# A change to a kernel

A Trainium2 kernel in Tile for eight cores. Each change is traced through the code before it is run; then its result is given, and at the end why.

## The inputs

From the reference program:

~~~python
D_MODEL = 1024
BATCH = 1
SEQ = 256
DEPTH = 2
CHUNK = 64
QBLK = 128
N_ATTN_HEADS = 8
ATTN_HEAD_DIM = 64
N_IDX_HEADS = 8
IDX_HEAD_DIM = 64
TOPK_MAX = 256
N_GLA_HEADS = 4
GLA_HEAD_K = 64
GLA_HEAD_V = 128
GLA_GATE_RANK = 16
GLA_GATE_TAU = 16.0
D_FF = 2816
PLE_DIM = 256
EPS = 1e-6
ATTN_W = N_ATTN_HEADS * ATTN_HEAD_DIM
IDX_Q_W = N_IDX_HEADS * IDX_HEAD_DIM
GLA_K_W = N_GLA_HEADS * GLA_HEAD_K
GLA_V_W = N_GLA_HEADS * GLA_HEAD_V
SPLIT_SIZES = (ATTN_W, ATTN_W, ATTN_W, IDX_Q_W, IDX_HEAD_DIM, N_IDX_HEADS,
               GLA_K_W, GLA_K_W, GLA_V_W, GLA_V_W, GLA_GATE_RANK, D_MODEL, D_MODEL)
W_IN = 5720
kernel_name = "hybrid_dsa_gla_macaron_ple"
_drawn_inputs = setup_float32
def setup_float32(seed: int = 0) -> dict:
    key = jax.random.key(0)
    ks = jax.random.split(key, 24)
    nrm = lambda k, shape, fan: jax.random.normal(k, shape, jnp.float32) * (fan ** -0.5)
    gain = lambda k, shape: 1.0 + 0.01 * jax.random.normal(k, shape, jnp.float32)
    L = DEPTH
    return {
        "x": jax.random.normal(ks[0], (BATCH, SEQ, D_MODEL), jnp.float32),
        "p": jax.random.normal(ks[1], (DEPTH, BATCH, SEQ, PLE_DIM), jnp.float32),
        "w_in": nrm(ks[2], (L, D_MODEL, W_IN), D_MODEL),
        "gla_gate_w2": nrm(ks[3], (L, GLA_GATE_RANK, GLA_K_W), GLA_GATE_RANK),
        "gla_gate_b": 0.1 * jax.random.normal(ks[4], (L, GLA_K_W), jnp.float32),
        "gla_norm": gain(ks[5], (L, GLA_HEAD_V)),
        "w_branch_a": nrm(ks[6], (L, ATTN_W, D_MODEL), ATTN_W),
        "w_branch_b": nrm(ks[7], (L, GLA_V_W, D_MODEL), GLA_V_W),
        "w_out": nrm(ks[8], (L, D_MODEL, D_MODEL), D_MODEL),
        "norm_ff1": gain(ks[9], (L, D_MODEL)),
        "norm_mix": gain(ks[10], (L, D_MODEL)),
        "norm_ff2": gain(ks[11], (L, D_MODEL)),
        "norm_ple": gain(ks[12], (L, D_MODEL)),
        "ff1_w_gate": nrm(ks[13], (L, D_MODEL, D_FF), D_MODEL),
        "ff1_w_up": nrm(ks[14], (L, D_MODEL, D_FF), D_MODEL),
        "ff1_w_down": nrm(ks[15], (L, D_FF, D_MODEL), D_FF),
        "ff2_w_gate": nrm(ks[16], (L, D_MODEL, D_FF), D_MODEL),
        "ff2_w_up": nrm(ks[17], (L, D_MODEL, D_FF), D_MODEL),
        "ff2_w_down": nrm(ks[18], (L, D_FF, D_MODEL), D_FF),
        "ple_w_proj": nrm(ks[19], (L, PLE_DIM, D_MODEL), PLE_DIM),
        "ple_w_gate": nrm(ks[20], (L, D_MODEL, D_MODEL), D_MODEL),
        "norm_final": gain(ks[21], (D_MODEL,)),
    }
def setup_float32(seed=0):
    import zlib
    import numpy as np
    out = dict(_drawn_inputs(seed))
    spreads = {}
    factors = {'gla_gate_b': 3.043,
     'gla_norm': 8.0,
     'norm_ff1': 4.909,
     'norm_mix': 3.511,
     'norm_ff2': 8.0,
     'norm_ple': 8.0,
     'norm_final': 5.49}
    for name, (base, spread) in spreads.items():
        noise = np.random.default_rng([zlib.crc32(name.encode()), seed]).standard_normal(out[name].shape)
        drawn = base * np.exp(spread * noise) if base else spread * noise
        out[name] = __import__('jax').numpy.asarray(drawn.astype(out[name].dtype))
    for name, factor in factors.items():
        out[name] = (out[name] * factor).astype(out[name].dtype)
    return out
def setup_inputs():
    return {k: jnp.asarray(v).astype(jnp.bfloat16) for k, v in setup_float32(0).items()}
~~~

## The kernel

This version passes the check below. Parts that the changes do not touch are left out, as marked.

~~~python
import ml_dtypes
import numpy as np
import concourse.bass as bass
from concourse import mybir
BF = mybir.dt.bfloat16
FP = mybir.dt.float16
F32 = mybir.dt.float32
I32 = mybir.dt.int32
AF = mybir.ActivationFunctionType
OP = mybir.AluOpType
AX = mybir.AxisListType
G = [list(range(8))]
ALL = ("core_a", "core_b", "hbm")
L, S, D, R8, NR = 2, 256, 1024, 8, 32
FT = D // 128
DFF = 352
KT = ((0, 128), (128, 128), (256, 96))
EPS = 1e-6
NEG = -1.0e30
INADM = -2.0e30
O_AQ, O_AK, O_AV, O_IQ, O_IK, O_IW = 0, 512, 1024, 1536, 2048, 2112
O_GQ, O_GK, O_GV, O_GR, O_GA, O_MA, O_MB = 2120, 2376, 2632, 3144, 3656, 3672, 4696
# ... lines 23 to 42 left out
    same = (s // 64) == (t // 64)
# ... lines 44 to 62 left out
def kernel(tc, ins, outs):
# ... lines 64 to 72 left out
    with tc.sbuf_pool(name="const", bufs=1) as cp, tc.sbuf_pool(name="wts", bufs=2) as wp, \
            tc.sbuf_pool(name="act", bufs=1) as ap, tc.psum_pool(name="ps", bufs=7) as pp, tc.psum_pool(name="wps", bufs=1) as wpp:
        def ps(name):
            return pp.tile([128, 512], F32, name=name, tag="ps")
        def T(shape, dt, name, bufs=None):
            return ap.tile(shape, dt, name=name, tag=name, **({"bufs": bufs} if bufs else {}))
        xrow = cp.tile([32, D], BF, name="xrow")
        nc.sync.dma_start(out=xrow[:], in_=ins["x"][0, :, :])
        idb = cp.tile([128, 128], BF, name="idb")
        nc.scalar.dma_start(out=idb[:], in_=d_idb[:, :])
        NV = 4 * L + 1
        grow1 = cp.tile([L * 8, 128], BF, name="grow1")
# ... lines 85 to 88 left out
        def want(key, shape, bufs, parts):
            def alloc():
                if key not in Wt:
                    Wt[key] = wp.tile(shape, BF, name=key[0] + "_t", tag=key[0] if key[0] not in ("g1", "g2") else "g", bufs=bufs)
                return Wt[key]
            for cost, fn in parts:
                queue.append((cost, key, alloc, fn))
        def pump(anchor, us):
            while queue and us > 0:
                cost, _, alloc, fn = queue.pop(0)
                last[0] = anchor
                us -= cost
                t = alloc()
                for d in fn(t):
                    if anchor is not None:
                        tc.add_manual_dep(d.ins, anchor.ins.name, mybir.DependencyInfo(
                            mybir.DependencyClass.Sync, mybir.DependencyReason.DATA), reason="pace")
        last = [None]
        def W(key):
            while any(q[1] == key for q in queue):
                pump(last[0], 0.01)
            return Wt[key]
        def kp(ap_):
            return ap_.rearrange("(k p) f -> p k f", p=128)
        def ff_gu(l, f):
            def half(nm, off, k0):
                def fn(t):
                    return [nc.sync.dma_start(out=t[:, k0:k0 + 4, off:off + DFF],
                                              in_=kp(ins[f"{f}_w_{nm}"][l, :, :])[:, k0:k0 + 4, :])]
                return fn
            want(("gu", l, f), [128, 8, 2 * DFF], 3,
                 [(1.1, half("gate", 0, 0)), (1.1, half("gate", 0, 4)), (1.1, half("up", DFF, 0)), (1.1, half("up", DFF, 4))])
        def ff_dn(l, f):
            src = ins[f"{f}_w_down"]
            want(("dn", l, f), [128, 3, D], 2, [
                (1.5, lambda t: [nc.sync.dma_start(out=t[:, 0:2, :], in_=src[l, 0:256, :].rearrange("(k p) f -> p k f", p=128))]),
                (0.6, lambda t: [nc.sync.dma_start(out=t[0:96, 2, :], in_=src[l, 256:352, :])])])
        def mix_idx(l):
            w = ins["w_in"]
            want(("wik", l), [128, 8, 136], 2, [(2.2, lambda t: [
                nc.sync.dma_start(out=t[:, :, 0:64], in_=kp(w[l, :, O_IK:O_IK + 64])),
                nc.sync.dma_start(out=t[:, :, 64:136], in_=kp(w[l, :, O_IK:O_IK + 72]))])])
            want(("wiq", l), [128, 8, 512], 2, [(3.2, lambda t: [
                nc.sync.dma_start(out=t[:], in_=kp(w[l, :, O_IQ:O_IQ + 512]))])])
        def mix_own(l):
            w = ins["w_in"]
            def cols(off, n, at, mul=None):
                m = n if mul is None else mul
                def fn(t):
                    return [nc.sync.dma_start(out=t[:, :, at:at + n], in_=kp(w[l, :, bass.ds(off, n)]))]
                return fn
# ... lines 140 to 148 left out
        def mix_out(l):
            want(("wbr", l), [128, 8, 128], 2, [(1.5, lambda t: [
                nc.sync.dma_start(out=t[0:64, :, :], in_=ins["w_branch_a"][l, :, :].rearrange("(r p) f -> p r f", p=64)),
                nc.sync.dma_start(out=t[64:128, :, :], in_=ins["w_branch_b"][l, :, :].rearrange("(r p) f -> p r f", p=64))])])
            want(("wo", l), [128, D], 2, [(0.8, lambda t: [nc.sync.dma_start(out=t[:], in_=ins["w_out"][l, :, :])])])
        def ple(l):
            want(("pw", l), [128, 2, D], 1, [(1.5, lambda t: [
                nc.sync.dma_start(out=t[:], in_=kp(ins["ple_w_proj"][l, :, :]))])])
            want(("pg", l), [128, 8, D], 1, [
                (1.5, (lambda k: lambda t: [nc.sync.dma_start(out=t[:, k:k + 2, :], in_=kp(ins["ple_w_gate"][l, :, :])[:, k:k + 2, :])])(k))
                for k in (0, 2, 4, 6)])
# ... lines 160 to 169 left out
        epst = cp.tile([128, 1], F32, name="epst")
        nc.vector.memset(epst[:], EPS)
        mhalf = cp.tile([128, 2], F32, name="mhalf")
        nc.gpsimd.memset(mhalf[:], -0.5)
        pwarm = wpp.tile([128, 512], F32, name="pwarm")
        onesw = cp.tile([128, 512], BF, name="onesw")
        nc.vector.memset(onesw[:], 1.0 / D)
        onesm = onesw[:, 0:128]
        nrow = cp.tile([32, 128], BF, name="nrow")
        nc.vector.memset(nrow[:], 0.0)
        w2 = cp.tile([33, L, 64], BF, name="w2")
        nc.vector.memset(w2[:], 0.0)
        grow2 = cp.tile([(NV - L) * 8, 128], BF, name="grow2")
# ... lines 183 to 189 left out
        id16 = cp.tile([128, 128], FP, name="id16")
        idf = cp.tile([128, 128], F32, name="idf")
        c16 = cp.tile([128, 2, 512], FP, name="c16")
        c32 = cp.tile([128, 304], F32, name="c32")
        adm = cp.tile([32, 256], BF, name="adm")
        gaT = cp.tile([33, S], FP, name="gaT")
        nc.gpsimd.memset(gaT[:], 0.0)
        nc.gpsimd.memset(gaT[32:33, :], 1.0)
        prow = cp.tile([32, L, 256], BF, name="prow")
        sel16 = cp.tile([128, 32], FP, name="sel16")
        gnT = cp.tile([128, 32], F32, name="gnT")
        pT = cp.tile([128, 2 * L, NR], BF, name="pT")
        causal2, bmask = c32[:, 0:256], c32[:, 288:304]
        def late_loads(anchor):
            pump(anchor, 2.0)
            dep(nc.sync.dma_start(out=id16[:], in_=d_id[:, :]), anchor)
            dep(nc.sync.dma_start(out=c16[:], in_=d16[:, :].rearrange("p (b f) -> p b f", b=2)), anchor)
            dep(nc.sync.dma_start(out=c32[:], in_=d32[:, :]), anchor)
            dep(nc.sync.dma_start(out=adm[:], in_=dadm[bass.ds(pid, 1), :, :].rearrange("o p f -> (o p) f")), anchor)
            dep(nc.sync.dma_start(out=prow[:], in_=ins["p"][:, 0, :, :].rearrange("l r f -> r l f")), anchor)
        def dep(d, anchor):
            tc.add_manual_dep(d.ins, anchor.ins.name, mybir.DependencyInfo(
                mybir.DependencyClass.Sync, mybir.DependencyReason.DATA), reason="pace")
        with tc.manual_schedule(engines={mybir.EngineType.PE, mybir.EngineType.Activation, mybir.EngineType.DVE, mybir.EngineType.Pool}):
            xps = []
            for j in range(2):
                xp = pp.tile([128, 1024], BF, name="xp", tag="ps")
# ... lines 217 to 219 left out
            gp1 = pp.tile([128, 1024], BF, name="gp", tag="ps")
            nc.tensor.transpose(gp1[:, 0:L * 8], grow1[:], idb[0:L * 8, 0:L * 8])
            gains = cp.tile([128, NV, 8], F32, name="gains")
            nc.vector.tensor_copy(gains[:, 0:L].rearrange("p a b -> p (a b)"), gp1[:, 0:L * 8])
            def setup_gains():
                gp2 = pp.tile([128, 1024], BF, name="gp", tag="ps")
                n2 = (NV - L) * 8
                nc.tensor.transpose(gp2[:, 0:n2], grow2[:], idb[0:n2, 0:n2])
                nc.tensor.transpose(gp2[:, 128:160], nrow[:], idb[0:32, 0:32])
                nc.vector.tensor_copy(gains[:, L:].rearrange("p a b -> p (a b)"), gp2[:, 0:n2])
                nc.vector.tensor_scalar(gnT[:], gp2[:, 128:160], 0.5, None, OP.mult)
            def setup_rest():
                ppp = pp.tile([128, 1024], BF, name="ppp", tag="ps")
                for k in range(2 * L):
                    nc.tensor.transpose(ppp[:, k * NR:(k + 1) * NR], prow[:, k // 2, (k % 2) * 128:(k % 2 + 1) * 128], idb[0:32, 0:32])
                nc.vector.tensor_copy(idf[:], id16[:])
                nc.vector.tensor_copy(sel16[:], c32[:, 256:288])
                nc.vector.tensor_copy(pT[:].rearrange("p a b -> p (a b)"), ppp[:, 0:2 * L * NR])
            XT = [128, 4, NR]
            def flat(t):
                return t[:].rearrange("p a b -> p (a b)")
            def warm(n):
                for _ in range(n):
                    nc.tensor.matmul(pwarm[:], onesm, onesw[:], start=True, stop=True)
            cur = {}
            def scales(gi):
                g2 = T([128, FT, NR], F32, "g2")
                nc.gpsimd.tensor_tensor(g2[:], gains[:, gi].unsqueeze(2).to_broadcast([128, FT, NR]),
                                        cur["rs"][:].unsqueeze(1).to_broadcast([128, FT, NR]), OP.mult)
                cur["g2"] = g2
            def row_scale(xs):
                ss = ps("ss")
                for j in range(2):
                    sq = T(XT, BF, f"sq{j}")
                    nc.scalar.activation(flat(sq), xs[j], AF.Square)
                    for k in range(4):
                        nc.tensor.matmul(ss[:, 0:NR], onesm, sq[:, k, :], start=(j + k == 0), stop=(j * 4 + k == FT - 1))
                ln = T([128, NR], F32, "ln")
                nc.scalar.activation(ln[:], ss[:, 0:NR], AF.Ln, bias=epst[:, 0:1])
                rs = T([128, NR], F32, "rs", 2)
                nc.scalar.activation(rs[:], ln[:], AF.Exp, scale=-0.5)
                return ln, rs
            def inv_scale(ln):
                irs = T([128, NR], F32, "irs", 2)
                nc.scalar.activation(irs[:], ln[:], AF.Exp, scale=0.5)
                return irs
            def norm(ys):
                xg = [T(XT, FP, f"xg{j}") for j in range(2)]
                for j in range(2):
                    nc.vector.tensor_tensor(xg[j][:], ys[j].rearrange("p (a b) -> p a b", b=NR), cur["g2"][:, 4 * j:4 * j + 4], OP.mult)
                ln, rs = row_scale(ys)
                return xg, ln, rs
            def factor(ln, rs):
                f = T([128, NR], F32, "f")
                a = nc.vector.tensor_tensor(f[:], rs[:], cur["irs"][:], OP.mult)
                cur["irs"], cur["rs"] = inv_scale(ln), rs
                return f, a
            def keep(ys):
                xn = []
                for j in range(2):
                    t = T([128, 128], F32, f"x{j}", 2)
                    nc.vector.tensor_copy(t[:], ys[j])
                    xn.append(t)
                return xn
            def reduce_rows(emit, xs, us):
                dst = [T([128, R8, 128], FP, f"red{j}") for j in range(2)]
                srcs = [emit(0), emit(1)]
                with tc.collective(replica_groups=G, shared_outs=[d[:] for d in dst], sems=2) as cc:
                    incs = [cc.remote_dma_broadcast_einops(dst[j][:], srcs[j][0][:].rearrange("p s a b -> p s (a b)"),
                                                           remote_sem=cc.sems[j], rearrange="R p S f -> S p R f") for j in range(2)]
                    for j in range(2):
                        cc.wait_inc(cc.sems[j], incs[j], acquire=[dst[j][:]])
                pump(srcs[1][1], us)
                ys = []
                for j in range(2):
                    y = ps("ysum")
                    nc.tensor.matmul(y[:, 0:128], idf[:], xs[j][:], start=True, stop=False)
                    ys.append(y)
                warm(5)
                for j in range(2):
                    for r in range(R8):
                        nc.tensor.matmul(ys[j][:, 0:128], id16[:], dst[j][:, r, :], start=False, stop=(r == R8 - 1))
                return [y[:, 0:128] for y in ys]
            def evac(dst, pst, f0, nf, scale, eng):
                o = dst[:, :, f0:f0 + nf, :].rearrange("p s k r -> p k s r")
                i = pst[:, 0:nf * 256].rearrange("p (k s r) -> p k s r", k=nf, s=R8)
                for k in range(nf):
                    if eng == "act":
                        a = nc.scalar.activation(o[:, k], i[:, k], AF.Copy, scale=scale)
                    else:
                        a = nc.vector.tensor_scalar(o[:, k], i[:, k], scale, None, OP.mult)
                return a
            GROUPS = (((0, 2, "act"), (2, 2, "dve")), ((0, 2, "act"), (2, 1, "dve"), (3, 1, "act")))
            def partial(j, mm, scale):
                src = T([128, R8, 4, NR], FP, f"asrc{j}")
                psts = [ps("pd") for _ in GROUPS[j]]
                if j == 0:
                    for b in range(2):
                        mm(psts[b][:, 0:256], 2 * b, (0, 1))
                for b, (f0, nf, eng) in enumerate(GROUPS[j]):
                    for kk in range(nf):
                        mm(psts[b][:, kk * 256:(kk + 1) * 256], 4 * j + f0 + kk, (2,) if j == 0 and kk == 0 else (0, 1, 2))
                    a = evac(src, psts[b], f0, nf, scale, eng)
                return src, a
            def v3(t, n=256):
                return t[:, 0:n].rearrange("p (a b) -> p a b", b=NR)
            def ffn(l, f, ys, us, us2, gnext, first=False):
                gu = W(("gu", l, f))
                if first:
                    ln, rs = row_scale(ys)
                    xg = [T(XT, FP, f"xg{j}") for j in range(2)]
                    for j in range(2):
                        xf = T(XT, F32, f"xf{j}")
                        nc.vector.tensor_tensor(xf[:], ys[j].rearrange("p (a b) -> p a b", b=NR),
                                                gains[:, l, 4 * j:4 * j + 4].unsqueeze(2).to_broadcast(XT), OP.mult)
                        fop = nc.vector.tensor_tensor(xg[j][:], xf[:], rs[:].unsqueeze(1).to_broadcast(XT), OP.mult)
                    cur["rs"], cur["irs"] = rs, inv_scale(ln)
                else:
                    xg, ln, rs = norm(ys)
                    fr, fop = factor(ln, rs)
                hT = [T([128, R8, 4, NR], FP, f"hT{j}") for j in range(2)]
                fall = T([128, R8, NR], F32, "fall")
                dst = [t[:].rearrange("p a b c -> p a (b c)") for t in hT] + [fall[:]]
                src = [flat(xg[0]), flat(xg[1])]
                if not first:
                    src.append(fr[:])
                with tc.collective(replica_groups=G, shared_outs=dst[0:len(src)], sems=len(src)) as cc:
                    for j in range(len(src)):
                        inc = cc.remote_dma_broadcast_einops(dst[j], src[j], remote_sem=cc.sems[j], repeat="R p f -> S p R f")
                        cc.wait_inc(cc.sems[j], inc, acquire=[dst[j]])
                if first:
                    late_loads(fop)
                pump(fop, us)
                xs = keep(ys)
                nc.scalar.preload_act_table_set("silu_and_others")
                warm(7)
                if first:
                    setup_gains()
                scales(gnext)
                fa = fall[:].rearrange("p a b -> p (a b)")
                aT = T([128, 3, S], FP, "aT")
                pt = {}
                def mms(w_, c, half):
                    c0, cn = KT[c]
                    if (w_, c) not in pt:
                        pt[w_, c] = ps("pgu")
                    for k in range(4 * half, 4 * half + 4):
                        nc.tensor.matmul(v3(pt[w_, c])[0:cn], gu[:, k, w_ * DFF + c0:w_ * DFF + c0 + cn], hT[k // 4][:, :, k % 4, :],
                                         start=(k == 0), stop=(k == FT - 1))
                def gate(c):
                    cn = KT[c][1]
                    sg = T([128, S], F32, f"sg{c}")
                    if first:
                        nc.scalar.activation(sg[0:cn, :], pt[0, c][0:cn, 0:256], AF.Silu)
                        return sg
                    nc.vector.tensor_tensor(sg[0:cn, :], pt[0, c][0:cn, 0:256], fa[0:cn, :], OP.mult)
                    nc.scalar.activation(sg[0:cn, :], sg[0:cn, :], AF.Silu)
                    nc.vector.tensor_tensor(sg[0:cn, :], sg[0:cn, :], fa[0:cn, :], OP.mult)
                    return sg
                def up(c, sg):
                    cn = KT[c][1]
                    nc.vector.scalar_tensor_tensor(aT[0:cn, c, :], pt[1, c][0:cn, 0:256], 1.0 / 16, sg[0:cn, :], OP.mult, OP.mult)
# ... lines 382 to 398 left out
                def mm(o, ft, cs):
                    for c in cs:
                        cn = KT[c][1]
                        nc.tensor.matmul(o, dn[0:cn, c, ft * 128:(ft + 1) * 128], aT[0:cn, c, :], start=(c == 0), stop=(c == 2))
                if first:
                    setup_rest()
                return reduce_rows(lambda j: partial(j, mm, 8.0), xs, us2)
            H = slice(64, 128)
            def mixer(l, ys):
                mall = T([32, R8, 256], BF, "mall")
                oall = T([128, R8, S], FP, "oall")
                oaall = T([64, R8, S], FP, "oaall")
                hT = [T([128, R8, 4, NR], FP, f"hT{j}") for j in range(2)]
                ik = T([128, R8, NR], F32, "ik")
                dst = [hT[0][:].rearrange("p a b c -> p a (b c)"), ik[:], hT[1][:].rearrange("p a b c -> p a (b c)"),
                       mall[:], oall[H], oaall[:]]
                with tc.collective(replica_groups=G, shared_outs=dst, sems=6) as cc:
                    def send(i, src):
                        inc = cc.remote_dma_broadcast_einops(dst[i], src, remote_sem=cc.sems[i], repeat="R p f -> S p R f")
                        cc.wait_inc(cc.sems[i], inc, acquire=[dst[i]])
                    fin = mixer_body(l, ys, send, hT, ik, mall, oall, oaall)
                return fin()
            def mixer_body(l, ys, send, hT, ik, mall, oall, oaall):
                wik, wiq = W(("wik", l)), W(("wiq", l))
                xg, ln, rs = norm(ys)
                h = lambda k: xg[k // 4][:, k % 4, :]
                hTk = lambda k: hT[k // 4][:, :, k % 4, :]
                ikl = T([128, NR], F32, "ikl")
                pik = ps("pik")
# ... lines 428 to 449 left out
                wsel = T([128, 16], F32, "wsel")
                iwv = T([128, 2], F32, "iwv")
                for j in range(2):
                    nc.vector.scalar_tensor_tensor(wsel[:, 8 * j:8 * j + 8], piw[:, 0:8], 512.0 ** -0.5, bmask[:, 8 * j:8 * j + 8],
                                                   OP.mult, OP.mult, accum_out=iwv[:, j:j + 1])
                wab, wsg = T([128, 1], F32, "wab"), T([128, 1], F32, "wsg")
                selw = T([128, 32], FP, "selw")
                nc.scalar.activation(wab[:], iwv[:, 1:2], AF.Abs)
                nc.scalar.activation(wsg[:], iwv[:, 1:2], AF.Sign)
                nc.vector.tensor_scalar(selw[:], sel16[:], wsg[:, 0:1], None, OP.mult)
                piq = ps("piq")
                for pr in range(4):
                    for k in range(FT):
                        nc.tensor.matmul(piq[:, pr * NR:(pr + 1) * NR], wiq[:, k, pr * 128:(pr + 1) * 128], h(k),
                                         start=(k == 0), stop=(k == FT - 1))
                iq = T([128, 128], F32, "iq")
                nc.scalar.copy(iq[:], piq[:, 0:128])
                warm(2)
                hR = T([128, FT, R8, NR], FP, "hR")
                pga, pq0, pq1 = ps("pga"), ps("pq"), ps("pq")
                def proj(pst, c0, n, ks, m0=0):
                    for k in ks:
                        nc.tensor.matmul(v3(pst)[0:n], win[:, k, c0:c0 + n], hTk(k), start=(k == 0), stop=(k == FT - 1))
# ... lines 473 to 518 left out
                def rows(b):
                    for k in range(FT):
                        nc.tensor.matmul(prw[:, b * 256:(b + 1) * 256], hR[:, k, 4 * b:4 * b + 4, :].rearrange("p a b -> p (a b)"),
                                         win[:, k, 256:512], start=(k == 0), stop=(k == FT - 1))
                rows(0)
                E = T([128, 2, 512], F32, "E")
# ... lines 525 to 531 left out
                def gates(j):
                    for k in range(FT):
                        nc.tensor.matmul(v3(pm[:, j * 256:(j + 1) * 256]), win[:, k, 512 + 128 * j:640 + 128 * j], hTk(k),
                                         start=(k == 0), stop=(k == FT - 1))
# ... lines 536 to 547 left out
                nc.gpsimd.tensor_tensor(qe[H], q2, E[H, :, 0:128], OP.mult)
                nc.gpsimd.tensor_tensor(ke[H], k2, E[H, :, 128:256], OP.mult)
                send(3, msk[:])
                pump(mop, 2.0)
                nc.gpsimd.tensor_tensor(ks[H], k2[:, 0, :], E[H, 0, 384:512], OP.mult)
                nc.gpsimd.tensor_tensor(qs[H], q2[:, 1, :], E[H, 1, 384:512], OP.mult)
                nc.vector.tensor_tensor(qo[H], q2[:, :, 64:128], E[H, :, 320:384], OP.mult)
                nc.vector.tensor_tensor(ko[H], k2[:, :, 0:64], E[H, :, 256:320], OP.mult)
                gates(0)
                warm(2)
                pA = ps("pA")
                for b in range(2):
                    nc.tensor.matmul(pA[:, b * 128:(b + 1) * 128], ke[H, b, :], qe[H, b, :], start=True, stop=True)
                AT = T([128, 2, 128], FP, "AT")
                nc.vector.tensor_tensor(flat(AT), pA[:, 0:256], causal2, OP.mult)
                sgr = T([128, 2, 64], F32, "sgr")
                nc.vector.scalar_tensor_tensor(flat(sgr), flat(thr), 1.0, flat(gr), OP.add, OP.mult)
                warm(3)
                pks = pp.tile([128, 1024], FP, name="pks", tag="ps")
# ... lines 567 to 585 left out
                rst = T([128, 2], F32, "rst")
                nc.gpsimd.tensor_scalar(ssq[:], ssq[:], EPS, None, OP.add)
                nc.gpsimd.tensor_tensor(rst[:], ssq[:], mhalf[:], OP.pow)
                ob = T([128, 2, 64], FP, "ob")
                pls = [ps("pl0"), ps("pl1")]
                blk = ((1, 128, 256), (0, 0, 128))
                for b, o, n in blk:
                    nc.tensor.matmul(pls[b][:, 0:n], qT[0:64, b * 128:(b + 1) * 128], kT[0:64, 0:n], start=True, stop=False,
                                     skip_group_check=True)
                warm(3)
                osrc = T([128, S], FP, "osrc")
                thg = T([128, 512], F32, "thg")
                oasrc = T([64, S], FP, "oasrc")
                wbr, wo = W(("wbr", l)), W(("wo", l))
                for b, o, n in blk:
                    for r in range(4):
                        nc.tensor.matmul(pls[b][32 * r:32 * r + 32, 0:n], idb[0:32, 0:32], mall[:, 4 * b + r, 0:n],
                                         start=False, stop=True, tile_position=(0, 32 * r), skip_group_check=True)
                nmx = T([128, 2], F32, "nmx")
                P = T([128, 384], FP, "P")
                sm = T([128, 2], F32, "sm")
                rsm = T([128, 2], F32, "rsm")
                Dg = T([128, 2, 128], FP, "Dg")
                for b, o, n in blk:
                    nc.vector.tensor_reduce(nmx[:, b:b + 1], pls[b][:, 0:n], AX.X, OP.max, negate=True)
                for b in range(2):
                    nc.vector.scalar_tensor_tensor(ob[:, b, :], po[:, b * 128:b * 128 + 64], rst[:, b:b + 1], sgr[:, b, :], OP.mult, OP.mult)
                for b, o, n in blk:
                    nc.scalar.activation(P[:, o:o + n], pls[b][:, 0:n], AF.Exp, bias=nmx[:, b:b + 1], accum_out=sm[:, b:b + 1])
                    nc.vector.reciprocal(rsm[:, b:b + 1], sm[:, b:b + 1])
                    nc.vector.tensor_scalar(Dg[:, b, :], id16[:], rsm[:, b:b + 1], None, OP.mult)
                gates(1)
                pbt = pp.tile([128, 1024], FP, name="pbt", tag="ps")
# ... lines 619 to 623 left out
                PT = T([128, 384], FP, "PT")
# ... lines 625 to 629 left out
                pov0, pov1 = ps("pov0"), ps("pov1")
                nc.tensor.matmul(pov1[0:64, 0:128], v[:, 0, 0:64], PT[:, 128:256], start=True, stop=False)
                nc.tensor.matmul(pov1[0:64, 0:128], v[:, 1, 0:64], PT[:, 256:384], start=False, stop=True)
                nc.vector.tensor_copy(oasrc[:, 128:256], pov1[0:64, 0:128])
                nc.tensor.matmul(pov0[0:64, 0:128], v[:, 0, 0:64], PT[:, 0:128], start=True, stop=True)
                aop = nc.scalar.copy(oasrc[:, 0:128], pov0[0:64, 0:128])
                send(5, oasrc[:])
                nc.scalar.activation(thg[:], pm[:], AF.Tanh, scale=0.5)
                pump(aop, 2.0)
                nc.scalar.preload_act_table_set("natural_log_exp_and_others")
                m1 = [T([128, S], FP, f"m1{j}") for j in range(2)]
                warm(4)
                pyb = ps("pyb")
                for r in range(R8):
                    nc.tensor.matmul(pyb[:, 0:256], wbr[H, r, :], oall[H, r, :], start=(r == 0), stop=(r == R8 - 1))
                nc.vector.scalar_tensor_tensor(m1[1][:], thg[:, 256:512], 1.0, pyb[:, 0:256], OP.add, OP.mult)
# ... lines 646 to 651 left out
                for b in range(4):
                    for kk in range(2):
                        ft = 2 * b + kk
                        nc.tensor.matmul(pds[b][:, kk * 256:(kk + 1) * 256], wo[:, ft * 128:(ft + 1) * 128], m1[1][:],
                                         start=(kk == 0), stop=False, skip_group_check=True)
                def emit(j):
                    for b in (2 * j, 2 * j + 1):
                        for kk in range(2):
                            ft = 2 * b + kk
                            nc.tensor.matmul(pds[b][:, kk * 256:(kk + 1) * 256], wo[:, ft * 128:(ft + 1) * 128], m1[0][:],
                                             start=False, stop=True, skip_group_check=True)
                        a = evac(src[j], pds[b], 2 * (b % 2), 2, 0.5, "act" if b % 2 == 0 else "dve")
                    return src[j], a
                return lambda: reduce_rows(emit, xs, 2.2)
            def ple_stage(l, ys):
                pw, pgw = W(("pw", l)), W(("pg", l))
                hs, ln, rs = norm(ys)
                fr, _ = factor(ln, rs)
                if l + 1 < L:
                    scales(l + 1)
                nc.scalar.preload_act_table_set("silu_and_others")
                ppe = ps("ppe")
                for ft in range(FT):
                    for k in range(2):
                        nc.tensor.matmul(ppe[:, ft * NR:(ft + 1) * NR], pw[:, k, ft * 128:(ft + 1) * 128], pT[:, 2 * l + k, :],
                                         start=(k == 0), stop=(k == 1))
                pe = T([128, 256], F32, "pe")
                nc.scalar.activation(pe[:], ppe[:, 0:256], AF.Copy, scale=0.5)
                xn = []
                for j in range(2):
                    pgt = ps("pgt")
                    for ft in range(4):
                        for k in range(FT):
                            nc.tensor.matmul(pgt[:, ft * NR:(ft + 1) * NR], pgw[:, k, (4 * j + ft) * 128:(4 * j + ft + 1) * 128],
                                             hs[k // 4][:, k % 4, :], start=(k == 0), stop=(k == FT - 1))
                    th = T([128, 128], F32, f"th{j}")
                    nc.vector.tensor_tensor(th[:].rearrange("p (a b) -> p a b", b=NR), v3(pgt, 128),
                                            fr[:].unsqueeze(1).to_broadcast(XT), OP.mult)
                    nc.scalar.activation(th[:], th[:], AF.Tanh, scale=0.5)
                    nc.vector.scalar_tensor_tensor(th[:], th[:], 1.0, pe[:, 128 * j:128 * j + 128], OP.add, OP.mult)
                    t = T([128, 128], F32, f"xn{j}")
                    a = nc.vector.tensor_tensor(t[:], ys[j], th[:], OP.add)
                    xn.append(t)
                nc.scalar.preload_act_table_set("natural_log_exp_and_others")
                return xn
            ys = [t[:, 0:128] for t in xps]
            for l in range(L):
                ys = ffn(l, "ff1", ys, 4.5 if l == 0 else 7.0, 2.2, L + l, first=(l == 0))
                ys = mixer(l, ys)
                ys = ffn(l, "ff2", ys, 7.0, 6.0, 3 * L + l)
                ys = [t[:] for t in ple_stage(l, ys)]
            xgs = []
            sqs = []
            for j in range(2):
                xg = T(XT, F32, f"xg{j}")
                nc.vector.tensor_tensor(xg[:], ys[j].rearrange("p (a b) -> p a b", b=NR),
                                        gains[:, 4 * L, 4 * j:4 * j + 4].unsqueeze(2).to_broadcast(XT), OP.mult)
                xgs.append(xg)
# ... lines 710 to 722 left out
            nc.scalar.activation(rr[:, 0:1], ss[0:32, 0:1], AF.Ln, bias=epst[0:32, 0:1])
            nc.scalar.activation(rr[:, 1:2], rr[:, 0:1], AF.Exp, scale=-0.5)
            orow = T([32, D], BF, "orow")
            oall = wp.tile([32, R8, D], BF, name="ofin", tag="pg", bufs=1)
            nc.scalar.activation(orow[:, 0:512], pfs[0][0:32, :], AF.Copy, scale=rr[:, 1:2])
            nc.vector.tensor_scalar(orow[:, 512:1024], pfs[1][0:32, :], rr[:, 1:2], None, OP.mult)
            with tc.collective(replica_groups=G, shared_outs=[oall[:]], sems=2) as cc:
                incs = [cc.remote_dma_broadcast_einops(oall[:, :, 512 * j:512 * j + 512], orow[:, 512 * j:512 * j + 512],
                                                       remote_sem=cc.sems[j], repeat="R p f -> S p R f") for j in range(2)]
                for j in range(2):
                    cc.wait_inc(cc.sems[j], incs[j], acquire=[oall[:, :, 512 * j:512 * j + 512]])
            for j in range(2):
                nc.sync.dma_start(out=out[0].rearrange("(a r) f -> r a f", r=32)[:, :, 512 * j:512 * j + 512],
                                  in_=oall[:, :, 512 * j:512 * j + 512])
~~~

## The check

Each version is built for the chip and then run in the instruction-level simulator with its race detector on. The run must end, and the outputs must be finite and agree with the reference within bounds. A version can fail by a data race, a semaphore race, a deadlock, NaN or inf, wrong values, a read of memory that it has not written, or a refusal by the build. The simulator fills memory that was never written with NaN and refuses most reads of bytes that still belong to an earlier tile. Tile gives a tile its slot at its first write; tiles of one tag take their slots in the order in which the code first writes them, while other ready work may be reordered; a deadlock over slots is found when the kernel is built. The race detector takes semaphore waits and drains, with what follows from them, as order. Queue order serves between TensorE's matmuls and transposes, except in the row-tile case below; on another engine it does not order a compute instruction's write after an earlier compute instruction's read, whatever the distance. It also counts as data races, when nothing orders them, two engines on one PSUM bank and 32-partition quadrant, reads included; two matmuls from different row tiles of one tiling mode into one bank and quadrant; and two Pool instructions in which different Q7 cores both read or both write the same 16 partitions, the cores being counted from each operand's start partition. A wait on an engine's compute instruction covers its earlier compute instructions. Most reads of SBUF or PSUM bytes last written under another tensor's name are refused, padding included.

## Change 1, to the kernel above

~~~diff
--- before.py
+++ after.py
@@ -281,15 +281,46 @@
                     nc.vector.tensor_copy(t[:], ys[j])
                     xn.append(t)
                 return xn
+            class Block:
+                def __init__(self, tiles, reduce):
+                    self.n = 2 if reduce else 0
+                    self.red = [T([128, R8, 128], FP, f"red{j}", 2) for j in range(self.n)]
+                    self.dst = [t[:] for t in self.red] + tiles
+                    self.cm = tc.collective(replica_groups=G, shared_outs=self.dst, sems=len(self.dst))
+                    self.cc = self.cm.__enter__()
+                def put(self, i, src, **kw):
+                    inc = self.cc.remote_dma_broadcast_einops(self.dst[i], src, remote_sem=self.cc.sems[i], **kw)
+                    self.cc.wait_inc(self.cc.sems[i], inc, acquire=[self.dst[i]])
+                def send(self, i, src):
+                    self.put(self.n + i, src, repeat="R p f -> S p R f")
+                def scatter(self, j, src):
+                    self.put(j, src, rearrange="R p S f -> S p R f")
+                def close(self):
+                    self.cm.__exit__(None, None, None)
+            def ff_bufs():
+                st = {"hT": [T([128, R8, 4, NR], FP, f"hT{j}", 2) for j in range(2)], "fall": T([128, R8, NR], F32, "fall", 2)}
+                return st, [t[:].rearrange("p a b c -> p a (b c)") for t in st["hT"]] + [st["fall"][:]]
+            def mix_bufs():
+                st = {"hT": [T([128, R8, 4, NR], FP, f"hT{j}", 2) for j in range(2)], "ik": T([128, R8, NR], F32, "ik"),
+                      "mall": T([32, R8, 256], BF, "mall"), "oall": T([128, R8, S], FP, "oall"), "oaall": T([64, R8, S], FP, "oaall")}
+                h = [t[:].rearrange("p a b c -> p a (b c)") for t in st["hT"]]
+                return st, [h[0], st["ik"][:], h[1], st["mall"][:], st["oall"][H], st["oaall"][:]]
+            def end_bufs():
+                t = wp.tile([32, R8, D], BF, name="ofin", tag="pg", bufs=1)
+                return {"out": t}, [t[:, :, 512 * j:512 * j + 512] for j in range(2)]
+            H = slice(64, 128)
+            def advance(bufs):
+                cur["blk"].close()
+                cur["st"], tiles = bufs()
+                cur["blk"] = Block(tiles, True)
             def reduce_rows(emit, xs, us):
-                dst = [T([128, R8, 128], FP, f"red{j}") for j in range(2)]
+                blk = cur["blk"]
+                dst = blk.red
                 srcs = [emit(0), emit(1)]
-                with tc.collective(replica_groups=G, shared_outs=[d[:] for d in dst], sems=2) as cc:
-                    incs = [cc.remote_dma_broadcast_einops(dst[j][:], srcs[j][0][:].rearrange("p s a b -> p s (a b)"),
-                                                           remote_sem=cc.sems[j], rearrange="R p S f -> S p R f") for j in range(2)]
-                    for j in range(2):
-                        cc.wait_inc(cc.sems[j], incs[j], acquire=[dst[j][:]])
-                pump(srcs[1][1], us)
+                for j in range(2):
+                    blk.scatter(j, srcs[j][0][:].rearrange("p s a b -> p s (a b)"))
+                if us:
+                    pump(srcs[1][1], us)
                 ys = []
                 for j in range(2):
                     y = ps("ysum")
@@ -323,7 +354,7 @@
                 return src, a
             def v3(t, n=256):
                 return t[:, 0:n].rearrange("p (a b) -> p a b", b=NR)
-            def ffn(l, f, ys, us, us2, gnext, first=False):
+            def ffn(l, f, ys, us, us2, gnext, bufs, nwarm, first=False):
                 gu = W(("gu", l, f))
                 if first:
                     ln, rs = row_scale(ys)
@@ -337,25 +368,21 @@
                 else:
                     xg, ln, rs = norm(ys)
                     fr, fop = factor(ln, rs)
-                hT = [T([128, R8, 4, NR], FP, f"hT{j}") for j in range(2)]
-                fall = T([128, R8, NR], F32, "fall")
-                dst = [t[:].rearrange("p a b c -> p a (b c)") for t in hT] + [fall[:]]
-                src = [flat(xg[0]), flat(xg[1])]
+                blk, hT, fall = cur["blk"], cur["st"]["hT"], cur["st"]["fall"]
+                for j in range(2):
+                    blk.send(j, flat(xg[j]))
                 if not first:
-                    src.append(fr[:])
-                with tc.collective(replica_groups=G, shared_outs=dst[0:len(src)], sems=len(src)) as cc:
-                    for j in range(len(src)):
-                        inc = cc.remote_dma_broadcast_einops(dst[j], src[j], remote_sem=cc.sems[j], repeat="R p f -> S p R f")
-                        cc.wait_inc(cc.sems[j], inc, acquire=[dst[j]])
+                    blk.send(2, fr[:])
                 if first:
                     late_loads(fop)
                 pump(fop, us)
                 xs = keep(ys)
                 nc.scalar.preload_act_table_set("silu_and_others")
-                warm(7)
+                warm(nwarm)
                 if first:
                     setup_gains()
                 scales(gnext)
+                advance(bufs)
                 fa = fall[:].rearrange("p a b -> p (a b)")
                 aT = T([128, 3, S], FP, "aT")
                 pt = {}
@@ -403,22 +430,10 @@
                 if first:
                     setup_rest()
                 return reduce_rows(lambda j: partial(j, mm, 8.0), xs, us2)
-            H = slice(64, 128)
             def mixer(l, ys):
-                mall = T([32, R8, 256], BF, "mall")
-                oall = T([128, R8, S], FP, "oall")
-                oaall = T([64, R8, S], FP, "oaall")
-                hT = [T([128, R8, 4, NR], FP, f"hT{j}") for j in range(2)]
-                ik = T([128, R8, NR], F32, "ik")
-                dst = [hT[0][:].rearrange("p a b c -> p a (b c)"), ik[:], hT[1][:].rearrange("p a b c -> p a (b c)"),
-                       mall[:], oall[H], oaall[:]]
-                with tc.collective(replica_groups=G, shared_outs=dst, sems=6) as cc:
-                    def send(i, src):
-                        inc = cc.remote_dma_broadcast_einops(dst[i], src, remote_sem=cc.sems[i], repeat="R p f -> S p R f")
-                        cc.wait_inc(cc.sems[i], inc, acquire=[dst[i]])
-                    fin = mixer_body(l, ys, send, hT, ik, mall, oall, oaall)
-                return fin()
-            def mixer_body(l, ys, send, hT, ik, mall, oall, oaall):
+                blk, st_ = cur["blk"], cur["st"]
+                send = blk.send
+                hT, ik, mall, oall, oaall = (st_[n] for n in ("hT", "ik", "mall", "oall", "oaall"))
                 wik, wiq = W(("wik", l)), W(("wiq", l))
                 xg, ln, rs = norm(ys)
                 h = lambda k: xg[k // 4][:, k % 4, :]
@@ -454,9 +469,6 @@
                                                    OP.mult, OP.mult, accum_out=iwv[:, j:j + 1])
                 wab, wsg = T([128, 1], F32, "wab"), T([128, 1], F32, "wsg")
                 selw = T([128, 32], FP, "selw")
-                nc.scalar.activation(wab[:], iwv[:, 1:2], AF.Abs)
-                nc.scalar.activation(wsg[:], iwv[:, 1:2], AF.Sign)
-                nc.vector.tensor_scalar(selw[:], sel16[:], wsg[:, 0:1], None, OP.mult)
                 piq = ps("piq")
                 for pr in range(4):
                     for k in range(FT):
@@ -464,6 +476,9 @@
                                          start=(k == 0), stop=(k == FT - 1))
                 iq = T([128, 128], F32, "iq")
                 nc.scalar.copy(iq[:], piq[:, 0:128])
+                nc.scalar.activation(wab[:], iwv[:, 1:2], AF.Abs)
+                nc.scalar.activation(wsg[:], iwv[:, 1:2], AF.Sign)
+                nc.vector.tensor_scalar(selw[:], sel16[:], wsg[:, 0:1], None, OP.mult)
                 warm(2)
                 hR = T([128, FT, R8, NR], FP, "hR")
                 pga, pq0, pq1 = ps("pga"), ps("pq"), ps("pq")
@@ -548,13 +563,18 @@
                 nc.gpsimd.tensor_tensor(qe[H], q2, E[H, :, 0:128], OP.mult)
                 nc.gpsimd.tensor_tensor(ke[H], k2, E[H, :, 128:256], OP.mult)
                 send(3, msk[:])
-                pump(mop, 2.0)
+                pump(mop, 4.0 if l == 0 else 2.5)
                 nc.gpsimd.tensor_tensor(ks[H], k2[:, 0, :], E[H, 0, 384:512], OP.mult)
                 nc.gpsimd.tensor_tensor(qs[H], q2[:, 1, :], E[H, 1, 384:512], OP.mult)
                 nc.vector.tensor_tensor(qo[H], q2[:, :, 64:128], E[H, :, 320:384], OP.mult)
                 nc.vector.tensor_tensor(ko[H], k2[:, :, 0:64], E[H, :, 256:320], OP.mult)
                 gates(0)
-                warm(2)
+                pls = [ps("pl0"), ps("pl1")]
+                qblk = ((1, 128, 256), (0, 0, 128))
+                for b, o, n in qblk:
+                    nc.tensor.matmul(pls[b][:, 0:n], qT[0:64, b * 128:(b + 1) * 128], kT[0:64, 0:n], start=True, stop=False,
+                                     skip_group_check=True)
+                warm(1)
                 pA = ps("pA")
                 for b in range(2):
                     nc.tensor.matmul(pA[:, b * 128:(b + 1) * 128], ke[H, b, :], qe[H, b, :], start=True, stop=True)
@@ -587,17 +607,12 @@
                 nc.gpsimd.tensor_scalar(ssq[:], ssq[:], EPS, None, OP.add)
                 nc.gpsimd.tensor_tensor(rst[:], ssq[:], mhalf[:], OP.pow)
                 ob = T([128, 2, 64], FP, "ob")
-                pls = [ps("pl0"), ps("pl1")]
-                blk = ((1, 128, 256), (0, 0, 128))
-                for b, o, n in blk:
-                    nc.tensor.matmul(pls[b][:, 0:n], qT[0:64, b * 128:(b + 1) * 128], kT[0:64, 0:n], start=True, stop=False,
-                                     skip_group_check=True)
-                warm(3)
+                warm(1)
                 osrc = T([128, S], FP, "osrc")
                 thg = T([128, 512], F32, "thg")
                 oasrc = T([64, S], FP, "oasrc")
                 wbr, wo = W(("wbr", l)), W(("wo", l))
-                for b, o, n in blk:
+                for b, o, n in qblk:
                     for r in range(4):
                         nc.tensor.matmul(pls[b][32 * r:32 * r + 32, 0:n], idb[0:32, 0:32], mall[:, 4 * b + r, 0:n],
                                          start=False, stop=True, tile_position=(0, 32 * r), skip_group_check=True)
@@ -606,11 +621,11 @@
                 sm = T([128, 2], F32, "sm")
                 rsm = T([128, 2], F32, "rsm")
                 Dg = T([128, 2, 128], FP, "Dg")
-                for b, o, n in blk:
+                for b, o, n in qblk:
                     nc.vector.tensor_reduce(nmx[:, b:b + 1], pls[b][:, 0:n], AX.X, OP.max, negate=True)
                 for b in range(2):
                     nc.vector.scalar_tensor_tensor(ob[:, b, :], po[:, b * 128:b * 128 + 64], rst[:, b:b + 1], sgr[:, b, :], OP.mult, OP.mult)
-                for b, o, n in blk:
+                for b, o, n in qblk:
                     nc.scalar.activation(P[:, o:o + n], pls[b][:, 0:n], AF.Exp, bias=nmx[:, b:b + 1], accum_out=sm[:, b:b + 1])
                     nc.vector.reciprocal(rsm[:, b:b + 1], sm[:, b:b + 1])
                     nc.vector.tensor_scalar(Dg[:, b, :], id16[:], rsm[:, b:b + 1], None, OP.mult)
@@ -634,6 +649,7 @@
                 nc.tensor.matmul(pov0[0:64, 0:128], v[:, 0, 0:64], PT[:, 0:128], start=True, stop=True)
                 aop = nc.scalar.copy(oasrc[:, 0:128], pov0[0:64, 0:128])
                 send(5, oasrc[:])
+                advance(ff_bufs)
                 nc.scalar.activation(thg[:], pm[:], AF.Tanh, scale=0.5)
                 pump(aop, 2.0)
                 nc.scalar.preload_act_table_set("natural_log_exp_and_others")
@@ -662,7 +678,7 @@
                                              start=False, stop=True, skip_group_check=True)
                         a = evac(src[j], pds[b], 2 * (b % 2), 2, 0.5, "act" if b % 2 == 0 else "dve")
                     return src[j], a
-                return lambda: reduce_rows(emit, xs, 2.2)
+                return reduce_rows(emit, xs, 0)
             def ple_stage(l, ys):
                 pw, pgw = W(("pw", l)), W(("pg", l))
                 hs, ln, rs = norm(ys)
@@ -692,14 +708,20 @@
                     t = T([128, 128], F32, f"xn{j}")
                     a = nc.vector.tensor_tensor(t[:], ys[j], th[:], OP.add)
                     xn.append(t)
+                warm(5)
                 nc.scalar.preload_act_table_set("natural_log_exp_and_others")
                 return xn
             ys = [t[:, 0:128] for t in xps]
+            cur["st"], tiles = ff_bufs()
+            cur["blk"] = Block(tiles[0:2], False)
             for l in range(L):
-                ys = ffn(l, "ff1", ys, 4.5 if l == 0 else 7.0, 2.2, L + l, first=(l == 0))
+                ys = ffn(l, "ff1", ys, 4.5 if l == 0 else 9.0, 0, L + l, mix_bufs, 7 if l == 0 else 3, first=(l == 0))
                 ys = mixer(l, ys)
-                ys = ffn(l, "ff2", ys, 7.0, 6.0, 3 * L + l)
+                ys = ffn(l, "ff2", ys, 8.5, 6.0, 3 * L + l, ff_bufs if l + 1 < L else (lambda: ({}, [])), 7)
                 ys = [t[:] for t in ple_stage(l, ys)]
+            cur["blk"].close()
+            cur["st"], tiles = end_bufs()
+            cur["blk"] = Block(tiles, False)
             xgs = []
             sqs = []
             for j in range(2):
@@ -723,14 +745,12 @@
             nc.scalar.activation(rr[:, 0:1], ss[0:32, 0:1], AF.Ln, bias=epst[0:32, 0:1])
             nc.scalar.activation(rr[:, 1:2], rr[:, 0:1], AF.Exp, scale=-0.5)
             orow = T([32, D], BF, "orow")
-            oall = wp.tile([32, R8, D], BF, name="ofin", tag="pg", bufs=1)
+            oall = cur["st"]["out"]
             nc.scalar.activation(orow[:, 0:512], pfs[0][0:32, :], AF.Copy, scale=rr[:, 1:2])
             nc.vector.tensor_scalar(orow[:, 512:1024], pfs[1][0:32, :], rr[:, 1:2], None, OP.mult)
-            with tc.collective(replica_groups=G, shared_outs=[oall[:]], sems=2) as cc:
-                incs = [cc.remote_dma_broadcast_einops(oall[:, :, 512 * j:512 * j + 512], orow[:, 512 * j:512 * j + 512],
-                                                       remote_sem=cc.sems[j], repeat="R p f -> S p R f") for j in range(2)]
-                for j in range(2):
-                    cc.wait_inc(cc.sems[j], incs[j], acquire=[oall[:, :, 512 * j:512 * j + 512]])
+            for j in range(2):
+                cur["blk"].send(j, orow[:, 512 * j:512 * j + 512])
+            cur["blk"].close()
             for j in range(2):
                 nc.sync.dma_start(out=out[0].rearrange("(a r) f -> r a f", r=32)[:, :, 512 * j:512 * j + 512],
                                   in_=oall[:, :, 512 * j:512 * j + 512])
~~~

### Trace

1. The diff, in order.
   - `class Block`: opens a collective by hand. Its outputs are optional `red0/red1` (now 2 buffers) plus the passed tiles, with one semaphore per output.
   - `ff_bufs`, `mix_bufs`, `end_bufs`: tile makers. `hT0/1` and `fall` go to 2 buffers; `ik`, `mall`, `oall`, `oaall` keep one; `ofin` keeps tag `pg`. `H` moves up.
   - `advance`: closes the current block and opens the next.
   - `reduce_rows`: scatters into the open block; the pump becomes conditional.
   - `ffn`: sends into the open block, then `advance(bufs)` after `scales`.
   - `mixer`: takes its tiles from `cur["st"]`. `Abs`, `Sign` and `selw` move below `iq`.
   - Pump amounts and `warm` counts change.
   - The two `pls` opening matmuls move above `pA`; `blk` becomes `qblk`.
   - `advance(ff_bufs)` follows `send(5)`; the mixer returns `reduce_rows(emit, xs, 0)` directly.
   - `ple_stage` gains `warm(5)`. The main loop sets up the first block; the end closes it and opens one for the output.

2. Is every block used with matching indices? First block: n=0, outputs hT0, hT1. The first ffn calls `blk.send(0..1)` and skips index 2, since `if not first` guards it. Next, from `mix_bufs`: n=2, outputs red0, red1, hT0, ik, hT1, mall, oall[H], oaall, eight semaphores. `scatter(0)` and `scatter(1)` use 0 and 1; mixer send i uses 2+i, so `send(3, msk)` reaches index 5, mall, and `send(5)` index 7, oaall. These match the old order. From `ff_bufs` in the mixer: red0, red1, hT0, hT1, fall; sends 0..2 reach 2..4. At l=1 ff2 the lambda gives `({}, [])`, so only red0 and red1 exist, and both are scattered. Output block: n=0, two halves, sends 0 and 1. No semaphore is left without its put on the printed lines; some mixer sends are in left-out lines.

3. Do the double buffers suffice, or does a block need a slot freed only by later code? Name the hT pairs P0 (ff1, l=0), P1 (mixer 0), P2 (ff2 0), P3 (ff1 1), P4 (mixer 1), P5 (ff2 1). P1 opens inside ff1 before P0 is read by `mms`: two slots, both live. P2 opens in mixer 0 after `send(5)` and needs P0, whose readers are the ff1 gate and up matmuls, all earlier in code. P3 opens in ff2 0 before P2's reads and needs P1; its readers are `proj`, the `hR` work, `gates(0)` and `gates(1)`, which stands before `pbt`. P4 needs P2, read in ff2 0. P5 needs P3. Each is freed by earlier instructions, so no cycle arises.

4. The same for `red`: A (ff1 reduce) opens in ff1, B (mixer reduce) opens in the mixer, C (ff2 reduce) opens in ff2 and needs A. A's readers are the `ysum` matmuls with `dst[j][:, r, :]` in ff1. D, opened in ff1 1, needs B, read at mixer 0's end. Closed. `fall`: the first tile is never written, as `tiles[0:2]` leaves it out, and `gate` returns before reading `fa` when `first`. Later ones are ff2 0, ff1 1 and ff2 1; the third needs the first of these, read in ff2 0.

5. Single buffers `ik`, `mall`, `oall`, `oaall`: mixer 1's are opened in ff1 1. Mixer 0's last reads are the branch matmuls before its reduce, so the slots are free by code order. Does anything local write them between opening and arrival? No printed line does.

6. Are send sources rewritten while a block that sends them is still open? `asrc` is scattered into the `mix_bufs` block in ff1, which closes at `advance(ff_bufs)` in the mixer; the mixer's `evac(src[j], ...)` comes after. The mixer's scatter is in the block that ff2 closes before its `partial`. `xg` is sent in ff1 and closed there; mixer `norm` rewrites it later. ff2's `xg` and `f` are closed in ff2 before `ple_stage` writes both. ple's own `f` and `xg` are not sent. Each rewrite follows a close, as with the former `with` exits.

7. `scatter` now waits for index 0 before broadcasting index 1. Can cores block each other? Every core emits both sources first (`srcs = [emit(0), emit(1)]`), then broadcast 0, wait 0, broadcast 1, wait 1. Semaphore 0's peers need only their own broadcast 0, so the wait can be met even if it holds an engine.

8. Is `advance(ff_bufs)` too early in the mixer? `oall[H]` and `oaall` are read after it. Their `acquire` calls occur in `put`, before the close; ffn likewise reads hT after its close, and formerly did. `send(4)` is not printed, but `pyb` reads `oall[H, r, :]` before the last left-out range, so it lies in code before `pov0`. The next ready signal therefore stands behind all sends of this block.

9. Could a fast core write the next block's tiles on a slow core? The destinations are different slots, announced only when the block is opened and its slots are free. The ready protocol is the builder's; the Trainium skill does not say how it counts. The printed code keeps each block opened only after the former one is closed.

10. Moved `pls`. Reads `qT[0:64]` and `kT[0:64]`; their writes are in left-out lines. `q2` and `k2` have already been used above; whether they view the same tiles is not printed. PSUM: on the printed lines `pm`, pl0, pl1, `pA`, `pks`, `po` make six of seven slots, and `pA` is read at once by `AT`. On that count one more temporary would fit. `prw` is probably evacuated before; those lines are left out. `warm` uses its own bank.

11. Accumulation on `pls`: start=True covers columns 0:n on 128 partitions, later start=False with `tile_position=(0, 32 * r)` adds. `pA` (rows 64-127) goes to another bank, so no `first_mm` clears pls bits. The opening matmul starts at row 0, as do the mask matmuls: no different row tiles. The `nmx` reads follow both.

12. `Abs`/`Sign`: `iwv` is written above; `wsg` feeds `selw` in the same order; the moved-over lines read neither. Closed.

13. Pumps: the queue is in order of need and `W` forces the rest. Larger amounts load earlier; a load waits for its slot, whose readers need only weights queued before it. `us=0` skips the pump. `pg` for l=1 is far behind ff1 and mixer 1 parts, past ple 0. `ofin` shares tag `pg`, opened after ple 1's last `pgt` matmul is in code. Its two halves are disjoint slices of one tile given as two shared outputs; `acquire` already took such slices.

14. Space: red adds 2 x 2048, hT 2 x 2048, fall 1024, so 9216 bytes per partition. Known weights and constants are large, but `mix_own` and many mixer tiles are left out, so the total cannot be formed. This stays a risk.

15. The name `blk` in the mixer is now a `Block`; all printed loops say `qblk`. Left-out lines cannot be judged.

16. Weighing: no fault is certain. The riskiest new access is a peer's early write into hT and red slots while the previous phase still reads; step 9 closes it, since a block's slots are announced only when they are free. Remaining doubts are space and the builder's treatment of long blocks and split shared outputs. The forecast is a pass.

Verdict before the run: it passes the check (chance of passing: 71 in 100).

### Result

The version passed the check.

## Why change 1 passed

A near version deadlocked:

~~~text
concourse.bass_interp.DeadlockException: Deadlock detected!
Tile ofin_1954 (needed by I-1957, InstRemoteDMABroadcastHostgenTriggerAnt from kernel.py::290) is waiting for a slot of tag 'pg' of pool 'wts' (bufs=1); all of that tag's slots are held by pg_t_1935.
If the tiles on a line above must be live at the same time, raise bufs= for their tag or give some of them another tag.
Core 0, ins I-1958, InstRegisterAlu from kernel.py::290 deadlocked waiting for instruction I-1957, InstRemoteDMABroadcastHostgenTriggerAnt from kernel.py::290 to start in instruction I-1958
[cut]
~~~

From that version to this one:

~~~diff
--- before.py
+++ after.py
@@ -718,6 +718,9 @@
                 ys = ffn(l, "ff1", ys, 4.5 if l == 0 else 9.0, 0, L + l, mix_bufs, 7 if l == 0 else 3, first=(l == 0))
                 ys = mixer(l, ys)
-                ys = ffn(l, "ff2", ys, 8.5, 6.0, 3 * L + l, ff_bufs if l + 1 < L else end_bufs, 7)
+                ys = ffn(l, "ff2", ys, 8.5, 6.0, 3 * L + l, ff_bufs if l + 1 < L else (lambda: ({}, [])), 7)
                 ys = [t[:] for t in ple_stage(l, ys)]
+            cur["blk"].close()
+            cur["st"], tiles = end_bufs()
+            cur["blk"] = Block(tiles, False)
             xgs = []
             sqs = []
~~~

The easiest place to break is the output tile. `ofin` has tag `pg` with `bufs=1`, and so has the weight tile that `ple_stage` reads as `pgw`.

The near version passed `end_bufs` to the last ff2, so `advance` opened one block holding `red0`, `red1` and `ofin` before `ple_stage`. The message says that `ofin_1954`, needed by broadcast trigger I-1957, waits for a slot held by `pg_t_1935`. That slot is free only after the `pgt` matmuls, which read `hs`. `hs` comes from the `ys` of ff2's reduction, and that reduction needs the block's scatters. The message places I-1957 at `kernel.py::290`, which, counted from the hunk that starts at line 281, is `self.cc = self.cm.__enter__()`. So I-1957 belongs to the opening of the block and is not a scatter. Likely it is the signal that tells the peers that the block's tiles are ready, held until `ofin` has its slot, and the block's scatters depend on it.

The passing version gives the last ff2 `(lambda: ({}, []))`, so its block holds only `red0` and `red1`. `cur["blk"].close()`, `end_bufs()` and `Block(tiles, False)` come after the loop, behind the last `pgt` matmul. The deciding rule is in the code and the message: one slot, still needed by work that depends on the waiting instruction.

For `hT` and `fall`, bufs of 2 let the next block open while the former tiles are still to be read. The reads of each `red` pair stand in the code before the next pair is opened, so there the second buffer only spares the opening a wait for those reads to finish.

On a chip. No chip run of this version is shown, and a pass in the simulator leaves that open.

The trace in hindsight. The forecast was right. Step 13 decided it: it saw that `ofin` shares tag `pg` and opens after ple 1's last `pgt` matmul. Steps 3 to 5 closed the other slots.

Step 7 is false where it says "scatter now waits for index 0 before broadcasting index 1": `wait_inc` by default only declares the count and holds no engine, so nothing waits between the two broadcasts.

Step 16 named the hT and red slots as riskiest, while the near run points to `ofin`. For red its premise is false: each pair is read before the next one is opened, as step 4 shows. Step 14's 9216 recounts as 4096 + 4096 + 1024.

Steps 2, 3, 5, 6, 8, 10, 13, 14 and 15, at least, rest in part on left-out lines. The result settles the space doubt, the name `blk`, and the builder's acceptance of long blocks and two slices of one tile as shared outputs.

To carry over. When a collective is opened ahead of its use, list every output tile's tag and check that the slot's current holder has no reader that depends on a transfer of that same collective.
